# A change to a kernel

A Trainium2 kernel in Tile. Each change is traced through the code before it is run; then its result is given, and at the end why.

## The inputs

From the reference program:

~~~python
D_MODEL = 1024
BATCH = 1
SEQ = 512
DEPTH = 1
D_FF = 2816
MLSTM_HEADS = 4
MLSTM_DQK = 128
MLSTM_DV = 256
MLSTM_CHUNK = 64
CONV_WIDTH = 4
FOX_HEADS = 16
FOX_DH = 64
FOX_BLOCK = 128
N_MOD = 9
EPS = 1e-6
MLSTM_QK = MLSTM_HEADS * MLSTM_DQK
MLSTM_V = MLSTM_HEADS * MLSTM_DV
FOX_W = FOX_HEADS * FOX_DH
MIX_SPLITS = (MLSTM_QK, MLSTM_QK, MLSTM_V, MLSTM_V, MLSTM_HEADS, MLSTM_HEADS, FOX_W, FOX_W, FOX_W, FOX_HEADS, D_MODEL, D_MODEL)
MIX_WIDTH = 2 * MLSTM_QK + 2 * MLSTM_V + 2 * MLSTM_HEADS + 3 * FOX_W + FOX_HEADS + 2 * D_MODEL
kernel_name = "hybrid_mlstm_fox_macaron_adaln"
_drawn_inputs = setup_inputs
def setup_inputs(seed: int = 0) -> dict:
    key = jax.random.key(seed)
    ks = jax.random.split(key, 24)
    f32 = jnp.float32
    L = DEPTH
    D = D_MODEL
    def nrm(k, shape, scale):
        return jax.random.normal(k, shape, f32) * scale
    def gain(k, shape):
        return 1.0 + 0.05 * jax.random.normal(k, shape, f32)
    offs = _mix_offsets()
    b_mix = nrm(ks[9], (L, MIX_WIDTH), 0.02)
    b_mix = b_mix.at[:, offs[5]:offs[6]].add(jnp.linspace(3.0, 6.0, MLSTM_HEADS))
    b_mix = b_mix.at[:, offs[9]:offs[10]].add(jnp.linspace(2.0, 7.0, FOX_HEADS))
    return {
        "x": nrm(ks[0], (BATCH, SEQ, D), 1.0),
        "c": nrm(ks[1], (BATCH, D), 1.0),
        "w_ada": nrm(ks[2], (L, D, N_MOD * D), 0.5 * D ** -0.5),
        "b_ada": nrm(ks[3], (L, N_MOD * D), 0.02),
        "ffn1_norm_g": gain(ks[4], (L, D)),
        "ffn1_w_in": nrm(ks[5], (L, D, 2 * D_FF), D ** -0.5),
        "ffn1_w_out": nrm(ks[6], (L, D_FF, D), D_FF ** -0.5),
        "mix_norm_g": gain(ks[7], (L, D)),
        "w_mix": nrm(ks[8], (L, D, MIX_WIDTH), D ** -0.5),
        "b_mix": b_mix,
        "conv_w": nrm(ks[10], (L, CONV_WIDTH, 2 * MLSTM_QK), CONV_WIDTH ** -0.5),
        "conv_b": nrm(ks[11], (L, 2 * MLSTM_QK), 0.02),
        "mlstm_norm_g": gain(ks[12], (L, MLSTM_HEADS, MLSTM_DV)),
        "fox_q_norm_g": gain(ks[13], (L, FOX_HEADS, FOX_DH)),
        "fox_k_norm_g": gain(ks[14], (L, FOX_HEADS, FOX_DH)),
        "w_branch_a": nrm(ks[15], (L, MLSTM_V, D), MLSTM_V ** -0.5),
        "w_branch_b": nrm(ks[16], (L, FOX_W, D), FOX_W ** -0.5),
        "w_out": nrm(ks[17], (L, D, D), D ** -0.5),
        "ffn2_norm_g": gain(ks[18], (L, D)),
        "ffn2_w_in": nrm(ks[19], (L, D, 2 * D_FF), D ** -0.5),
        "ffn2_w_out": nrm(ks[20], (L, D_FF, D), D_FF ** -0.5),
    }
def setup_inputs(seed=0):
    import zlib
    import numpy as np
    out = dict(_drawn_inputs(seed))
    spreads = {}
    factors = {'b_ada': 3.69,
     'ffn1_norm_g': 7.629,
     'mix_norm_g': 8.0,
     'conv_b': 64.0,
     'mlstm_norm_g': 44.7,
     'fox_q_norm_g': 8.0,
     'fox_k_norm_g': 8.0,
     'ffn2_norm_g': 7.689,
     'conv_w': 3.448}
    for name, (base, spread) in spreads.items():
        noise = np.random.default_rng([zlib.crc32(name.encode()), seed]).standard_normal(out[name].shape)
        drawn = base * np.exp(spread * noise) if base else spread * noise
        out[name] = __import__('jax').numpy.asarray(drawn.astype(out[name].dtype))
    for name, factor in factors.items():
        out[name] = (out[name] * factor).astype(out[name].dtype)
    return out
~~~

## The kernel

This version passes the check below. Parts that the changes do not touch are left out, as marked.

~~~python
from contextlib import ExitStack
import concourse.bass as bass
from concourse import mybir
from concourse.masks import make_identity
F32 = mybir.dt.float32
F32R = mybir.dt.float32r
I32 = mybir.dt.int32
AF = mybir.ActivationFunctionType
ALU = mybir.AluOpType
AX = mybir.AxisListType
PSUM = bass.MemoryType.PSUM
DRAM = bass.MemoryType.DRAM
P = 128
T = 512
NT = 4
D = 1024
NK = 8
FF = 2816
NJ = 22
EPS = 1e-6
# ... lines 21 to 28 stand in the diff
MUL, ADD, SUB, MAX, MIN = ALU.mult, ALU.add, ALU.subtract, ALU.max, ALU.min
class Layer:
    def __init__(self, tc, es, A, out, dbg=None):
        self.tc, self.nc, self.es, self.A, self.out = tc, tc.nc, es, A, out
        self.dbg = dbg or {}
        pool = lambda name, **k: es.enter_context(tc.tile_pool(name=name, **k))
        self.cp = pool("const", bufs=1)
# ... lines 36 to 38 left out
        self.sp = pool("small", bufs=4)
        self.pg = pool("pg", bufs=4, space=PSUM)
        self.pt = pool("pt", bufs=4, space=PSUM)
        self.dp = pool("scr", bufs=1, space=DRAM)
        self.n = 0
    def nm(self, s):
        self.n += 1
        return f"{s}_{self.n}"
# ... lines 47 to 49 left out
    def raw(self, shape, dmas):
        t = self.wp.tile(shape, F32, name=self.nm("raw"), tag="raw", bufs=3)
# ... lines 52 to 54 left out
    def split(self, src, shape):
        nc = self.nc
        hi = self.wp.tile(shape, F32R, name=self.nm("wh"), tag="wh", bufs=4)
        lo = self.wp.tile(shape, F32R, name=self.nm("wl"), tag="wl", bufs=4)
        nc.scalar.activation(hi, src, AF.Copy)
        nc.vector.tensor_tensor(lo, src, hi, op=SUB)
        return hi, lo
    def w_stat(self, w, c0):
        sh = [P, NK, P]
        r = self.raw(sh, [(lambda t: t, w[:, c0:c0 + P].rearrange("(k p) n -> p k n", p=P))])
        return self.split(r, sh)
    def w_mov(self, w, r0, c0):
        sh = [P, 2, 512]
        r = self.raw(sh, [(lambda t: t, w[r0:r0 + 2 * P, c0:c0 + 512].rearrange("(k p) n -> p k n", p=P))])
        return self.split(r, sh)
    def mm3(self, ps, lh, ll, rh, rl, start, stop):
        mm = self.nc.tensor.matmul
        mm(ps, lh, rh, start=start, stop=False)
        mm(ps, lh, rl, start=False, stop=False)
        mm(ps, ll, rh, start=False, stop=stop)
    def gbank(self, shape=(P, 512)):
        return self.pg.tile(list(shape), F32, name=self.nm("g"), tag="g")
    def tbank(self, shape=(P, 512)):
        return self.pt.tile(list(shape), F32, name=self.nm("t"), tag="t")
    def rsqrt(self, v, n):
        nc, sp = self.nc, self.sp
        y = sp.tile([P, n], F32, name=self.nm("rq"), tag=f"rq{n}", bufs=4)
        t = sp.tile([P, n], F32, name=self.nm("rt"), tag=f"rt{n}", bufs=2)
        V = nc.vector
        V.tensor_scalar(y.bitcast(I32), v.bitcast(I32), 1, None, op0=ALU.logical_shift_right)
        V.tensor_scalar(y.bitcast(I32), y.bitcast(I32), -1, 0x5F3759DF, op0=MUL, op1=ADD)
        for _ in range(3):
            if n == 1:
                V.tensor_scalar(t, y, y, v, op0=MUL, op1=MUL)
            else:
                V.tensor_tensor(t, y, y, op=MUL)
                V.tensor_tensor(t, t, v, op=MUL)
            V.tensor_scalar(t, t, -0.5, 1.5, op0=MUL, op1=ADD)
            V.tensor_tensor(y, t, y, op=MUL)
# ... lines 94 to 107 stand in the diff
        put(R_CB, row(A["conv_b"]))
        put(R_QK, row(bm[:, 0:1024]))
        put(R_GG, row(bm[:, GA:GA + 2048]))
        put(R_MG, A["mlstm_norm_g"][0].rearrange("h (r p) -> (h r) p", p=P))
        put(R_FQ, A["fox_q_norm_g"][0].rearrange("(r h) p -> r (h p)", h=2))
        put(R_FK, A["fox_k_norm_g"][0].rearrange("(r h) p -> r (h p)", h=2))
        put(R_OM, row(bm[:, OM:OM + 1024]))
# ... lines 115 to 121 stand in the diff
        nc.gpsimd.memset(self.one, 1.0)
        self.oneR = cp.tile([P, 1], F32R, name="oneR")
        nc.scalar.activation(self.oneR, self.one, AF.Copy)
        self.mod_d = self.dp.tile([9, D], F32, name="mod_d")
# ... lines 126 to 139 stand in the diff
    def x_load(self, src):
        for tb in range(NT):
            for h in range(2):
                self.nc.sync.dma_start(self.x[tb][h], src[tb * P:(tb + 1) * P, h * 512:(h + 1) * 512])
    def u_tiles(self):
        self.uh = [self.up.tile([P, T], F32R, name=self.nm("uh"), tag=f"uh{k}") for k in range(NK)]
        self.ul = [self.up.tile([P, T], F32R, name=self.nm("ul"), tag=f"ul{k}") for k in range(NK)]
    def xnorm(self, tb, pool, in_place=False):
        nc, sp = self.nc, self.sp
        xn = pool.tile([P, 2, 512], F32, name=self.nm("xn"), tag="xn", bufs=2)
        ss = sp.tile([P, 2], F32, name=self.nm("ss"), tag="ss")
        v = sp.tile([P, 1], F32, name=self.nm("v"), tag="v")
        for h in range(2):
            nc.scalar.activation(xn[:, h, :], self.x[tb][h], AF.Square, accum_out=ss[:, h:h + 1])
        nc.vector.tensor_tensor(v, ss[:, 0:1], ss[:, 1:2], op=ADD)
        nc.vector.tensor_scalar(v, v, 1.0 / D, EPS, op0=MUL, op1=ADD)
        r = self.rsqrt(v, 1)
# ... lines 157 to 168 stand in the diff
        self.u_tiles()
        for hf in range(2):
            xn = [self.xnorm(2 * hf + i, pool) for i in range(2)]
            for k2 in range(NK // 2):
                b = self.tbank()
                for kk in range(2):
                    for i in range(2):
                        k = 2 * k2 + kk
                        nc.tensor.transpose(b[:, kk * 256 + i * P:kk * 256 + (i + 1) * P],
                                            xn[i][k // 4][:, k % 4 * P:(k % 4 + 1) * P], self.ident)
                for kk in range(2):
# ... lines 180 to 188 stand in the diff
        nc, A = self.nc, self.A
        acc = pool.tile([P, D], F32, name=self.nm("acc"), tag="xn", bufs=2)
        br = pool.tile([1, D], F32, name=self.nm("br"), tag="xn", bufs=2)
        for k in range(NK):
            r = self.raw([P, D], [(lambda t: t, A["w_ada"][0, k * P:(k + 1) * P, v * D:(v + 1) * D])])
            if k == 0:
                nc.sync.dma_start(br, A["b_ada"][:, v * D:(v + 1) * D])
                nc.vector.tensor_scalar(acc, r, self.ccol[:, 0:1], None, op0=MUL)
            else:
                nc.vector.scalar_tensor_tensor(acc, r, self.ccol[:, k:k + 1], acc, op0=MUL, op1=ADD)
            if k == NK - 1:
                hi, lo = self.split(acc, [P, D])
                for h in range(2):
                    b = bank()
                    s = slice(h * 512, (h + 1) * 512)
                    nc.tensor.matmul(b[0:1, :], self.oneR, hi[:, s], start=True, stop=False)
                    nc.tensor.matmul(b[0:1, :], self.oneR, lo[:, s], start=False, stop=True)
                    nc.vector.tensor_tensor(br[:, s], b[0:1, :], br[:, s], op=ADD)
                nc.sync.dma_start(self.mod_d[v:v + 1, :], br)
            yield
    def mod_cols(self, v, gain):
        nc, sp, cp = self.nc, self.sp, self.cp
        r = sp.tile([16, P], F32, name=self.nm("mr"), tag="mr", bufs=1)
        nc.sync.dma_start(r, self.mod_d[v:v + 2, :].rearrange("v (k p) -> (v k) p", p=P))
        b = self.tbank()
        nc.tensor.transpose(b[:, 0:16], r, self.ident[:16, :16])
        sh = cp.tile([P, NK], F32, name=f"sh{v}")
        G = cp.tile([P, NK], F32, name=f"G{v}")
        nc.vector.tensor_copy(sh, b[:, 0:NK])
        nc.vector.scalar_tensor_tensor(G, b[:, NK:2 * NK], 1.0, gain, op0=ADD, op1=MUL)
# ... lines 219 to 234 left out
    def ffn_in(self, w_in, j0, hp, tp, extra=None):
# ... lines 236 to 242 left out
    def ffn_in_halves(self, w_in, nj, hp, tp):
# ... lines 244 to 246 left out
        for h in range(2):
            for j in range(nj):
                c0, c1 = h * 256, (h + 1) * 256
# ... lines 250 to 252 left out
    def token_gemm(self, lhs, nk, w, half, done, tail=2, extra=None):
        nch = nk // 2
        bank = self.tbank if half == 0 else self.gbank
        ps = [bank() for _ in range(NT)]
        def step(tb, ch, wc):
            for k2 in range(2):
                k = 2 * ch + k2
                lh, ll = lhs(k)
                self.mm3(ps[tb], lh[:, tb * P:(tb + 1) * P], ll[:, tb * P:(tb + 1) * P],
                         wc[0][:, k2, :], wc[1][:, k2, :], k == 0, k == nk - 1)
# ... lines 263 to 269 left out
        for tb in range(NT):
# ... lines 271 to 273 left out
    def residual(self, factor, v, half, tp, final=False, ffn=True):
        nc = self.nc
        g = self.mod_bcast(v, half, tp)
        def done(tb, half, ps):
            s = slice(half * 512, (half + 1) * 512)
            t = tp.tile([P, 512], F32, name=self.nm("rs"), tag="t2", bufs=5 if ffn else 3)
            nc.vector.scalar_tensor_tensor(t, ps, factor, g, op0=MUL, op1=MUL)
            x = self.x[tb][half]
            nc.vector.tensor_tensor(x, x, t, op=ADD)
            if final:
                nc.sync.dma_start(self.out[0, tb * P:(tb + 1) * P, s], x)
        return done
    def start(self, hp, tp):
        nc, A, sp, cp = self.nc, self.A, self.sp, self.cp
# ... lines 288 to 291 left out
        xn = [self.xnorm(tb, tp, True) for tb in range(NT)]
        self.u_tiles()
        NJ0 = 3
        acc_ps = [self.gbank() for _ in range(4)] + [self.tbank() for _ in range(2)]
        cb = self.tbank()
        for k in range(NK):
            col = {}
            a = tp.tile([P, 2, P], F32, name=self.nm("ac"), tag="ac", bufs=2)
            for q in range(2):
# ... lines 301 to 304 left out
                for i in range(4):
                    cc = self.ccol[:, 4 * q + i:4 * q + i + 1]
                    if q + i == 0:
                        nc.vector.tensor_scalar(a, r[:, i], cc, None, op0=MUL)
                    else:
                        nc.vector.scalar_tensor_tensor(a, r[:, i], cc, a, op0=MUL, op1=ADD)
            for v in range(2):
# ... lines 312 to 320 stand in the diff
                                w_in[k * P:(k + 1) * P, i * FF:i * FF + NJ0 * P]) for i in range(2)])
            wh, wl = self.split(wr, sh)
# ... lines 323 to 329 stand in the diff
                    self.mm3(acc_ps[2 * j + i], wh[:, i, s], wl[:, i, s], self.uh[k], self.ul[k], k == 0, k == NK - 1)
        self.x_tiles()
# ... lines 332 to 337 stand in the diff
        w = A["w_mix"][0]
        sh = [P, NK, 96]
        r = self.wp.tile(sh, F32, name="rawg", tag="raw", bufs=3)
        nc.gpsimd.memset(r, 0.0)
        for c, o, n in ((0, IG, 4), (32, FG, 4), (64, FFG, 16)):
            nc.sync.dma_start(r[:, :, c:c + n], w[:, o:o + n].rearrange("(k p) n -> p k n", p=P))
        ps = self.gbank()
        self.gemm_stat(ps, self.split(r, sh), 0, T)
        t = lambda n, p=96: mp.tile([p, T], F32, name=n, tag=n, bufs=1)
        zf, e, l, F = t("gz"), t("ge"), t("gl"), t("gF")
        nc.vector.tensor_scalar(zf, ps[:96, :], self.gbias, None, op0=ADD)
        nc.scalar.activation(e, zf, AF.Abs)
        nc.scalar.activation(e, e, AF.Exp, scale=-1.0)
        nc.scalar.activation(l, e, AF.Ln, bias=1.0)
        nc.vector.scalar_tensor_tensor(l, zf, 0.0, l, op0=MIN, op1=SUB)
        nc.gpsimd.memset(e, 0.0)
        nc.vector.tensor_tensor_scan(F, l, e, 0.0, op0=ADD, op1=ADD)
        fs, M, gm = t("gfs", 4), t("gM", 4), t("ggm", 64)
        nc.gpsimd.memset(gm, 0.0)
        nc.scalar.activation(fs, F[32:36, :], AF.Copy)
        nc.vector.tensor_tensor(gm[0:4, :], zf[0:4, :], fs, op=SUB)
        nc.vector.tensor_tensor_scan(M, gm[0:4, :], gm[0:4, :], 0.0, op0=MAX, op1=MAX)
        nc.vector.tensor_tensor(fs, fs, M, op=ADD)
        nc.scalar.activation(gm[32:36, :], fs, AF.Exp, scale=-1.0)
        b = self.tbank()
        for tb in range(NT):
            nc.tensor.transpose(b[:, tb * 64:(tb + 1) * 64], gm[:, tb * P:(tb + 1) * P], self.ident[:64, :64])
        self.gcol = yp.tile([P, NT, 64], F32, name="gcol")
        nc.vector.tensor_copy(self.gcol, b[:, 0:256].rearrange("p (b c) -> p b c", b=NT))
        af = t("gaf", 80)
        nc.scalar.activation(af[64:80, :], F[64:80, :], AF.Copy, scale=-8.0)
# ... lines 369 to 372 left out
    def qk_conv(self, m, ps, ap, tp):
        nc, ca = self.nc, self.colA
        z = tp.tile([P, T + 4], F32, name=self.nm("cz"), tag="cz", bufs=2)
        y = tp.tile([P, T], F32, name=self.nm("cy"), tag="cy", bufs=2)
        nc.gpsimd.memset(z[:, 0:3], 0.0)
        nc.scalar.activation(z[:, 3:3 + T], ps, AF.Identity, bias=ca[:, R_QK + m:R_QK + m + 1])
        cw = lambda j: ca[:, R_CW + 8 * j + m:R_CW + 8 * j + m + 1]
        nc.vector.tensor_scalar(y, z[:, 0:T], cw(0), ca[:, R_CB + m:R_CB + m + 1], op0=MUL, op1=ADD)
        for j in range(1, 4):
            nc.vector.scalar_tensor_tensor(y, z[:, j:j + T], cw(j), y, op0=MUL, op1=ADD)
        nc.scalar.activation(y, y, AF.Silu)
        hi = ap.tile([P, T], F32R, name=self.nm("qkh"), tag="qk", bufs=16)
        lo = ap.tile([P, T], F32R, name=self.nm("qkl"), tag="qk", bufs=16)
        nc.scalar.activation(hi, y, AF.Copy)
        nc.vector.tensor_tensor(lo, y, hi, op=SUB)
        self.qk[m] = (hi, lo)
    def bias_bcast(self, pieces, ip):
        t = ip.tile([P, 512], F32, name=self.nm("bb"), tag="bb", bufs=1)
        c = 0
        for o, n in pieces:
            self.nc.sync.dma_start(t[:, c:c + n], self.A["b_mix"][0:1, o:o + n].to_broadcast([P, n]))
            c += n
# ... lines 395 to 415 stand in the diff
        vt = []
        for i in range(2):
            pair = [ap.tile([P, NT, 258], F32R, name=self.nm("vm"), tag="vm", bufs=6) for _ in range(2)]
            nc.scalar.activation(pair[0][:, :, 256:258], self.onz, AF.Copy)
            nc.scalar.activation(pair[1][:, :, 256:258], self.onz, AF.Copy, scale=0.0)
            vt.append(pair)
        def done(tb, ps):
            f = ip.tile([P, 512], F32, name=self.nm("vf"), tag="t2", bufs=3)
            nc.vector.tensor_tensor(f, ps, bb, op=ADD)
            for i in range(2):
                hi, lo = vt[i]
                s = slice(i * 256, (i + 1) * 256)
                nc.scalar.activation(hi[:, tb, 0:256], f[:, s], AF.Copy)
                nc.vector.tensor_tensor(lo[:, tb, 0:256], f[:, s], hi[:, tb, 0:256], op=SUB)
        def mk(ch):
            def make():
# ... lines 432 to 443 stand in the diff
        b4 = lambda t: t.rearrange("p (b t) -> p b t", b=NT)
        nc.gpsimd.tensor_tensor(b4(Mm), b4(Mb), self.maskM[:, None, :].to_broadcast([P, NT, P]), op=ADD)
        W = ip.tile([P, 1280], F32, name=self.nm("W"), tag="p6", bufs=5)
        Wh = ip.tile([P, 1280], F32R, name=self.nm("Wh"), tag="p6", bufs=5)
        Wl = ip.tile([P, 1280], F32R, name=self.nm("Wl"), tag="p6", bufs=5)
        for sb in range(NT):
            c0 = sb * P
            w = T - c0
            wd = max(w, 256)
            ps = self.tbank()
            s = slice(c0, c0 + P)
            self.mm3(ps[:, T - wd:], kh[:, s], kl[:, s], qh[:, T - wd:], ql[:, T - wd:], True, True)
            g = self.gcol[:, sb, h:h + 1]
            o = W_OFF[sb]
            nc.scalar.activation(W[:, o:o + P], Mm[:, s], AF.Exp, scale=-1.0, bias=g)
            if w > P:
                nc.scalar.activation(W[:, o + P:o + w], Mb[:, c0 + P:], AF.Exp, scale=-1.0, bias=g)
            ws = slice(o, o + w)
# ... lines 462 to 472 stand in the diff
                self.mm3(ps[:, :258], Wh[:, o:o + P], Wl[:, o:o + P], vh[:, sb, :], vl[:, sb, :], sb == 0, sb == tb)
            d = sp.tile([P, 1], F32, name=self.nm("d"), tag="d", bufs=4)
            nc.vector.tensor_scalar(d, ps[:, 256:257], -1.0, self.gcol[:, tb, 32 + h:33 + h], op0=MUL, op1=MAX)
            nc.vector.tensor_tensor(d, d, ps[:, 256:257], op=MAX)
            nc.vector.reciprocal(d, d)
            hn = h2[:, tb % 2, :]
            nc.vector.tensor_scalar(hn, ps[:, 0:256], d, None, op0=MUL)
            j = ip.tile([P, 256], F32, name=self.nm("hj"), tag="t2", bufs=3)
            nc.scalar.activation(j, hn, AF.Square, accum_out=ss[:, tb:tb + 1])
            hs.append(hn)
        v = sp.tile([P, NT], F32, name=self.nm("hv"), tag="hv", bufs=2)
# ... lines 484 to 492 stand in the diff
        tok = [ip.tile([P, 512], F32, name=self.nm("tk"), tag="tok", bufs=4) for _ in range(NT)]
        ss = sp.tile([P, NT, 8], F32, name=self.nm("fs"), tag="fs", bufs=2)
        def done(tb, ps):
            nc.vector.tensor_tensor(tok[tb], ps, bb, op=ADD)
            j = ip.tile([P, 512], F32, name=self.nm("fj"), tag="t2", bufs=3)
            nc.scalar.activation(j, tok[tb], AF.Square)
            nc.vector.tensor_reduce(ss[:, tb, :], j.rearrange("p (h d) -> p h d", h=8), AX.X, ADD)
        def mk(ch):
            def make():
                sh = [P, 2, 512]
                rows = w[ch * 256:(ch + 1) * 256]
                r = self.raw(sh, [(lambda t, i=i: t[:, :, i * 256:(i + 1) * 256],
                                   rows[:, c + o:c + o + 256].rearrange("(k p) n -> p k n", p=P))
                                  for i, c in enumerate((QF, KF))])
# ... lines 507 to 534 stand in the diff
            f = ip.tile([P, 256], F32, name=self.nm("vg"), tag="t2", bufs=3)
            nc.vector.tensor_tensor(f, ps[:, :256], bv[:, :256], op=ADD)
            for pr in range(2):
                f2 = f[:, pr * P:(pr + 1) * P].rearrange("p (h d) -> p h d", h=2)
                nc.scalar.activation(vt[pr][:, tb, :, 0:64], f2, AF.Copy)
                nc.gpsimd.tensor_tensor(vt[pr][:, tb, :, 64:P], f2, vt[pr][:, tb, :, 0:64], op=SUB)
        def mkv(ch):
            def make():
                sh = [P, 4, 256]
                r = self.raw(sh, [(lambda t: t, w[ch * 512:(ch + 1) * 512, VF + o:VF + o + 256]
                                   .rearrange("(k p) n -> p k n", p=P))])
# ... lines 546 to 558 stand in the diff
        Am = ip.tile([P, T], F32, name=self.nm("Am"), tag="bc", bufs=4)
        b4 = lambda t: t.rearrange("p (b t) -> p b t", b=NT)
        nc.gpsimd.tensor_tensor(b4(Am), b4(A0), self.maskF[:, None, :].to_broadcast([P, NT, P]), op=ADD)
        S = ip.tile([P, 1280], F32, name=self.nm("S"), tag="p6", bufs=5)
        mn = sp.tile([P, NT, 2], F32, name=self.nm("mn"), tag="mn", bufs=4)
        sm = sp.tile([P, NT], F32, name=self.nm("sm"), tag="sm", bufs=4)
        for qb in range(NT):
            w = max(256, (qb + 1) * P)
            s = slice(qb * P, (qb + 1) * P)
            ps = self.tbank()
            self.mm3(ps[:, :w], qh[rows, s], ql[rows, s], kh[rows, :w], kl[rows, :w], True, True)
            o = P_OFF[qb]
            nc.vector.tensor_tensor_reduce(out=S[:, o + qb * P:o + (qb + 1) * P], in0=ps[:, s], in1=Am[:, s],
                                           scale=-0.125, scalar=3e38, op0=ADD, op1=MIN, accum_out=mn[:, qb, 0:1])
            m = mn[:, qb, 0:1]
            if qb:
                nc.vector.tensor_tensor_reduce(out=S[:, o:o + qb * P], in0=ps[:, :qb * P], in1=A0[:, :qb * P],
                                               scale=-0.125, scalar=m, op0=ADD, op1=MIN, accum_out=mn[:, qb, 1:2])
# ... lines 577 to 586 stand in the diff
        nc.scalar.activation(Pl[:, 512:640], self.ident, AF.Copy, scale=0.0)
        def evac(b, n, o):
            nc.scalar.activation(Ph[:, o:o + n], b[:, :n], AF.Copy)
            nc.vector.tensor_tensor(Pl[:, o:o + n], b[:, :n], Ph[:, o:o + n], op=SUB)
        tr = lambda b, c, qb, kb: nc.tensor.transpose(b[:, c:c + P], S[:, P_OFF[qb] + kb * P:P_OFF[qb] + (kb + 1) * P], self.ident)
        b = self.tbank()
        for qb in range(NT):
            tr(b, qb * P, qb, 0)
        evac(b, 512, 0)
        b = self.tbank()
        tr(b, 0, 3, 3)
        for qb in range(1, NT):
            tr(b, qb * P, qb, 1)
        evac(b, 512, 640)
        b = self.tbank()
# ... lines 602 to 607 stand in the diff
        for kb, o, q0 in blk:
            for Px in (Ph, Pl):
                n += 1
                nc.tensor.matmul(po[:, q0:], vt[pr][:, kb, i % 2, :], Px[:, o:o + T - q0], start=n == 1, stop=n == 8)
        tmp = ip.tile([P, T], F32, name=self.nm("yt"), tag="t2", bufs=3)
        ot = slice(64 - hb, 128 - hb)
        nc.scalar.activation(tmp[rows, :], po[ot, :], AF.Copy)
        nc.vector.tensor_tensor(self.yb[2 * g + pr][rows, :], po[rows, :], tmp[rows, :], op=ADD)
# ... lines 616 to 622 stand in the diff
        ht = ip.tile([P, NT, P], F32, name=self.nm("ht"), tag="tok", bufs=4)
        nc.sync.dma_start(ht, self.h_d[:, m * P:(m + 1) * P].rearrange("(b p) n -> p b n", p=P))
        b = self.tbank()
        for tb in range(NT):
            nc.tensor.transpose(b[:, tb * P:(tb + 1) * P], ht[:, tb, :], self.ident)
# ... lines 628 to 633 stand in the diff
        self.gemm_stat(ps, self.w_stat(A["w_mix"][0], (GA, GB)[i] + m * P), 0, T)
        sg = bp.tile([P, T], F32, name=self.nm("sg"), tag="sg", bufs=2)
        nc.scalar.activation(sg, ps, AF.Sigmoid, bias=self.colA[:, R_GG + 8 * i + m:R_GG + 8 * i + m + 1])
        ps = self.gbank()
        wh, wl = self.w_stat(A[("w_branch_a", "w_branch_b")[i]][0], m * P)
        for k in range(NK):
            self.mm3(ps, wh[:, k, :], wl[:, k, :], self.y[k][0], self.y[k][1], k == 0, k == NK - 1)
        dst = sg if dst is None else dst
        nc.vector.tensor_tensor(dst, ps, sg, op=MUL)
        return dst
    def split_y(self, ys, bp):
        nc = self.nc
        self.y = []
        for y in ys:
            hi = bp.tile([P, T], F32R, name=self.nm("yh"), tag="yh", bufs=8)
            lo = bp.tile([P, T], F32R, name=self.nm("yl"), tag="yl", bufs=8)
            nc.scalar.activation(hi, y, AF.Copy)
            nc.vector.tensor_tensor(lo, y, hi, op=SUB)
            self.y.append((hi, lo))
    def run(self):
        nc, tc, A = self.nc, self.tc, self.A
        gain = lambda r: self.colA[:, r:r + NK]
        self.x_d = self.dp.tile([T, D], F32, name="x_d")
        self.h_d = self.dp.tile([T, D], F32, name="h_d")
        with tc.tile_pool(name="f1t", bufs=1) as tp:
            self.consts(tp)
            with tc.tile_pool(name="f1h", bufs=1) as hp:
                self.h_tiles(hp)
                j0 = self.start(hp, tp)
                ada = (s for v in (2, 3, 4) for s in self.ada_row(v, tp, self.gbank))
# ... lines 664 to 684 left out
            for k in range(NK):
                self.dump(f"u2_{k}", self.uh[k].bitcast(F32))
        ys = ExitStack()
        yp = ys.enter_context(tc.tile_pool(name="y", bufs=1))
        self.ya = [None] * NK
        self.yb = [self.xp.tile([P, T], F32, name=f"yb{m}", tag=f"x{m}") for m in range(NK)]
        self.qk = [None] * 8
        w_mix = A["w_mix"][0]
        with tc.tile_pool(name="gates", bufs=1) as mp:
            ws = [self.w_stat(w_mix, m * P) for m in range(4)]
            pp = [self.gbank() for _ in range(4)]
            for h in range(2):
                for m in range(4):
                    self.gemm_stat(pp[m], ws[m], h * 256, (h + 1) * 256)
            for m in range(4):
                self.qk_conv(m, pp[m], yp, mp)
            self.gates(mp, yp)
            for m in range(4, 8):
                ps = self.gbank()
                self.gemm_stat(ps, self.w_stat(w_mix, m * P), 0, T)
                self.qk_conv(m, ps, yp, mp)
        with tc.tile_pool(name="att", bufs=1) as ip:
            self.maskM = ip.tile([P, P], F32, name="maskM")
            self.maskF = ip.tile([P, P], F32, name="maskF")
            for t, fill, sgn in ((self.maskM, BIG, 1), (self.maskF, -BIG, -1)):
                nc.gpsimd.memset(t, 0.0)
                nc.gpsimd.affine_select(t, t, pattern=[[sgn, P]], compare_op=ALU.is_ge, fill=fill,
                                        base=0, channel_multiplier=-sgn)
            self.onz = ip.tile([P, NT, 2], F32, name="onz")
            nc.gpsimd.memset(self.onz[:, :, 0:1], 1.0)
# ... lines 715 to 736 stand in the diff
        with tc.tile_pool(name="br", bufs=1) as bp:
            self.mh = [bp.tile([P, T], F32R, name=f"mh{m}") for m in range(NK)]
            self.ml = [bp.tile([P, T], F32R, name=f"ml{m}") for m in range(NK)]
            self.split_y(self.ya, bp)
            ta = []
            for m in range(NK):
                ta.append(self.branch(m, 0, bp, yp.tile([P, T], F32, name=self.nm("ta"), tag="qk", bufs=16)))
            self.split_y(self.yb, bp)
            for m in range(NK):
                t = self.branch(m, 1, bp, None)
                nc.gpsimd.tensor_tensor(t, t, ta[m], op=ADD)
                nc.scalar.activation(self.mh[m], t, AF.Copy)
                nc.vector.tensor_tensor(self.ml[m], t, self.mh[m], op=SUB)
# ... lines 750 to 752 left out
            self.token_gemm(lhs, NK, A["w_out"][0], 0, self.residual(1.0, 5, 0, bp, ffn=False))
            G3, sh3 = self.mod_cols(6, gain(R_N3))
            self.token_gemm(lhs, NK, A["w_out"][0], 1, self.residual(1.0, 5, 1, bp, ffn=False))
        ys.close()
        with tc.tile_pool(name="f2t", bufs=1) as tp, tc.tile_pool(name="f2h", bufs=1) as hp:
            self.norm_phase(tp, G3, sh3)
            for k in range(NK):
                self.dump(f"u3_{k}", self.uh[k].bitcast(F32))
            self.h_tiles(hp)
            self.ffn_in_halves(A["ffn2_w_in"][0], 2, hp, tp)
            self.ffn_in(A["ffn2_w_in"][0], 2, hp, tp)
            lhs = lambda k: (self.hh[k], self.hl[k])
            self.token_gemm(lhs, NJ, A["ffn2_w_out"][0], 0, self.residual(0.5, 8, 0, tp, True))
# ... lines 766 to 769 left out
def hybrid_layer_kernel(tc, A, out, dbg=None):
    with ExitStack() as es:
        Layer(tc, es, A, out, dbg).run()
def kernel(**inputs):
# ... lines 774 to 778 left out
    arrays, A = {}, {}
    for name in _INS:
        a = np.ascontiguousarray(inputs[name])
        arrays[f"in_{name}_dram"] = a
        A[name] = nc.dram_tensor(f"in_{name}_dram", a.shape, mybir.dt.from_np(a.dtype), kind="ExternalInput").ap()
# ... lines 784 to 788 left out
~~~

## The check

Each version is built for the chip and then run in the instruction-level simulator with its race detector on. The run must end, and the outputs must be finite and agree with the reference within bounds. A version can fail by a data race, a semaphore race, a deadlock, NaN or inf, wrong values, a read of memory that it has not written, or a refusal by the build. The simulator fills memory that was never written with NaN and refuses most reads of bytes that still belong to an earlier tile. Tile gives a tile its slot at its first write; tiles of one tag take their slots in the order in which the code first writes them, while other ready work may be reordered; a deadlock over slots is found when the kernel is built. The race detector takes semaphore waits and drains, with what follows from them, as order. Queue order serves between TensorE's matmuls and transposes, except in the row-tile case below; on another engine it does not order a compute instruction's write after an earlier compute instruction's read, whatever the distance. It also counts as data races, when nothing orders them, two engines on one PSUM bank and 32-partition quadrant, reads included; two matmuls from different row tiles of one tiling mode into one bank and quadrant; and two Pool instructions in which different Q7 cores both read or both write the same 16 partitions, the cores being counted from each operand's start partition. A wait on an engine's compute instruction covers its earlier compute instructions. Most reads of SBUF or PSUM bytes last written under another tensor's name are refused, padding included.

## Change 1, to the kernel above

~~~diff
--- before.py
+++ after.py
@@ -21,8 +21,8 @@
 BIG = 1e30
 QM, KM, VM, OM, IG, FG, QF, KF, VF, FFG, GA, GB = (
     0, 512, 1024, 2048, 3072, 3076, 3080, 4104, 5128, 6152, 6168, 7192)
-R_C, R_N1, R_N2, R_N3, R_CW, R_CB, R_QK, R_GG, R_MG, R_FQ, R_FK, R_OM = (
-    0, 8, 16, 24, 32, 64, 72, 80, 96, 104, 112, 120)
+R_N2, R_N3, R_CW, R_CB, R_QK, R_GG, R_MG, R_FQ, R_FK, R_OM = 0, 8, 16, 48, 56, 64, 80, 88, 96, 104
+NROW = 112
 W_OFF = (0, 512, 896, 1152)
 P_OFF = (0, 128, 384, 768)
 PT_OFF = (0, 768, 1152, 512)
@@ -94,14 +94,13 @@
         return y
     def consts(self, tp):
         nc, cp, A = self.nc, self.cp, self.A
+        row = lambda ap: ap.rearrange("o (r p) -> (o r) p", p=P)
+        bm = A["b_mix"]
+        self.rowsC = tp.tile([32, P], F32, name="rowsC")
+        for r, ap in ((0, row(A["c"])), (8, row(A["ffn1_norm_g"])), (16, row(A["b_ada"][:, 0:2048]))):
+            nc.scalar.dma_start(self.rowsC[r:r + ap.shape[0], :], ap)
         self.rowsA = tp.tile([P, P], F32, name="rowsA")
-        row = lambda ap: ap.rearrange("o (r p) -> (o r) p", p=P)
-        put = lambda r, ap: nc.scalar.dma_start(self.rowsA[r:r + ap.shape[0], :], ap)
-        bm = A["b_mix"]
-        put(R_C, row(A["c"]))
-        put(R_N1, row(A["ffn1_norm_g"]))
-        self.rowsB = tp.tile([16, P], F32, name="rowsB")
-        nc.scalar.dma_start(self.rowsB, row(A["b_ada"][:, 0:2048]))
+        put = lambda r, ap: nc.gpsimd.dma_start(self.rowsA[r:r + ap.shape[0], :], ap)
         put(R_N2, row(A["mix_norm_g"]))
         put(R_N3, row(A["ffn2_norm_g"]))
         put(R_CW, A["conv_w"][0].rearrange("j (m p) -> (j m) p", p=P))
@@ -115,7 +114,7 @@
         self.gbias = cp.tile([96, 1], F32, name="gbias")
         nc.gpsimd.memset(self.gbias, 0.0)
         for r, o, n in ((0, IG, 4), (32, FG, 4), (64, FFG, 16)):
-            nc.scalar.dma_start(self.gbias[r:r + n, :], bm[0, o:o + n].unsqueeze(1))
+            nc.gpsimd.dma_start(self.gbias[r:r + n, :], bm[0, o:o + n].unsqueeze(1))
         self.ident = cp.tile([P, P], F32, name="ident")
         make_identity(nc, self.ident)
         self.one = cp.tile([P, 1], F32, name="one")
@@ -126,14 +125,17 @@
     def cols(self):
         nc, cp = self.nc, self.cp
         b = self.tbank()
-        nc.tensor.transpose(b[:, 0:P], self.rowsA, self.ident)
-        self.colA = cp.tile([P, P], F32, name="colA")
-        nc.vector.tensor_copy(self.colA, b[:, 0:P])
-        nc.tensor.transpose(b[:, P:P + 16], self.rowsB, self.ident[:16, :16])
-        self.colB = cp.tile([P, 16], F32, name="colB")
-        nc.vector.tensor_copy(self.colB, b[:, P:P + 16])
+        nc.tensor.transpose(b[:, 0:32], self.rowsC, self.ident[:32, :32])
+        self.colC = cp.tile([P, 32], F32, name="colC")
+        nc.vector.tensor_copy(self.colC, b[:, 0:32])
         self.ccol = cp.tile([P, NK], F32, name="ccol")
-        nc.scalar.activation(self.ccol, self.colA[:, R_C:R_C + NK], AF.Silu)
+        nc.scalar.activation(self.ccol, b[:, 0:NK], AF.Silu)
+    def cols_rest(self):
+        nc, cp = self.nc, self.cp
+        b = self.tbank()
+        nc.tensor.transpose(b[:, 0:NROW], self.rowsA[:NROW, :], self.ident[:NROW, :NROW])
+        self.colA = cp.tile([P, NROW], F32, name="colA")
+        nc.vector.tensor_copy(self.colA, b[:, 0:NROW])
     def x_tiles(self):
         self.x = [[self.xp.tile([P, 512], F32, name=self.nm("x"), tag=f"x{2 * tb + h}") for h in range(2)]
                   for tb in range(NT)]
@@ -157,12 +159,15 @@
         for h in range(2):
             nc.vector.tensor_scalar(self.x[tb][h] if in_place else xn[:, h, :], self.x[tb][h], r, None, op0=MUL)
         return self.x[tb] if in_place else [xn[:, h, :] for h in range(2)]
-    def u_from(self, ps, k, c0, w, G, sh, pool):
+    def u_from(self, ps, k, c0, w, G, sh, pool, start=False):
         nc = self.nc
         uf = pool.tile([P, 512], F32, name=self.nm("uf"), tag="t2", bufs=5)
-        nc.vector.tensor_scalar(uf[:, :w], ps, G, sh, op0=MUL, op1=ADD)
+        if start:
+            nc.scalar.activation(uf[:, :w], ps, AF.Identity, scale=G, bias=sh)
+        else:
+            nc.vector.tensor_scalar(uf[:, :w], ps, G, sh, op0=MUL, op1=ADD)
         nc.scalar.activation(self.uh[k][:, c0:c0 + w], ps, AF.Identity, scale=G, bias=sh)
-        (nc.gpsimd if k % 2 else nc.vector).tensor_tensor(
+        (nc.gpsimd if k % 2 or start else nc.vector).tensor_tensor(
             self.ul[k][:, c0:c0 + w], uf[:, :w], self.uh[k][:, c0:c0 + w], op=SUB)
     def norm_phase(self, pool, G, sh):
         nc = self.nc
@@ -180,9 +185,9 @@
                     k = 2 * k2 + kk
                     self.u_from(b[:, kk * 256:(kk + 1) * 256], k, hf * 256, 256,
                                 G[:, k:k + 1], sh[:, k:k + 1], pool)
-    def gemm_stat(self, ps, w, c0, c1):
+    def gemm_stat(self, ps, w, c0, c1, ks=range(NK)):
         wh, wl = w
-        for k in range(NK):
+        for k in ks:
             self.mm3(ps[:wh.shape[2], c0:c1], wh[:, k, :], wl[:, k, :],
                      self.uh[k][:, c0:c1], self.ul[k][:, c0:c1], k == 0, k == NK - 1)
     def ada_row(self, v, pool, bank):
@@ -312,9 +317,9 @@
                 c = cb[:, 2 * k + v:2 * k + v + 1]
                 nc.tensor.matmul(c, a[:, v, :], self.one, start=True, stop=True)
                 m = sp.tile([P, 1], F32, name=self.nm("m"), tag="m", bufs=4)
-                nc.vector.tensor_tensor(m, c, self.colB[:, v * NK + k:v * NK + k + 1], op=ADD)
+                nc.vector.tensor_tensor(m, c, self.colC[:, 16 + v * NK + k:17 + v * NK + k], op=ADD)
                 if v:
-                    nc.vector.scalar_tensor_tensor(m, m, 1.0, self.colA[:, R_N1 + k:R_N1 + k + 1], op0=ADD, op1=MUL)
+                    nc.vector.scalar_tensor_tensor(m, m, 1.0, self.colC[:, 8 + k:9 + k], op0=ADD, op1=MUL)
                 col[v] = m
             sh = [P, 2, NJ0 * P]
             wr = self.raw(sh, [(lambda t, i=i: t[:, i, :],
@@ -323,7 +328,7 @@
             b = self.tbank()
             for tb in range(NT):
                 nc.tensor.transpose(b[:, tb * P:(tb + 1) * P], xn[tb][k // 4][:, k % 4 * P:(k % 4 + 1) * P], self.ident)
-            self.u_from(b, k, 0, T, col[1], col[0], tp)
+            self.u_from(b, k, 0, T, col[1], col[0], tp, True)
             for j in range(NJ0):
                 for i in range(2):
                     s = slice(j * P, (j + 1) * P)
@@ -332,6 +337,7 @@
         self.x_load(A["x"][0])
         for j in range(NJ0):
             self.ffn_h(acc_ps[2 * j], acc_ps[2 * j + 1], j, 0, T, hp, tp)
+        self.cols_rest()
         return NJ0
     def gates(self, mp, yp):
         nc, A, cp = self.nc, self.A, self.cp
@@ -395,21 +401,18 @@
         return t
     def u_gemm_tokens(self, chunks, width, done):
         ps = [self.gbank() for _ in range(NT)]
-        def step(tb, c):
-            wh, wl, k0, n = c
-            for i in range(n):
-                k = k0 + i
+        for n, make in enumerate(chunks):
+            wh, wl, k0, cnt = make()
+            for tb in range(NT):
                 s = slice(tb * P, (tb + 1) * P)
-                self.mm3(ps[tb][:, :width], self.uh[k][:, s], self.ul[k][:, s], wh[:, i, :], wl[:, i, :],
-                         k == 0, k == NK - 1)
-        for make in chunks[:-1]:
-            c = make()
-            for tb in range(NT):
-                step(tb, c)
-        c = chunks[-1]()
-        for tb in range(NT):
-            step(tb, c)
-            done(tb, ps[tb])
+                for i in range(cnt):
+                    k = k0 + i
+                    self.mm3(ps[tb][:, :width], self.uh[k][:, s], self.ul[k][:, s], wh[:, i, :], wl[:, i, :],
+                             k == 0, k == NK - 1)
+                if n == len(chunks) - 1:
+                    done(tb, ps[tb])
+                if tb % 2:
+                    yield
     def v_mlstm(self, half, ap, ip):
         nc, w = self.nc, self.A["w_mix"][0]
         bb = self.bias_bcast([(VM + half * 512, 512)], ip)
@@ -432,12 +435,11 @@
                 wh, wl = self.w_mov(w, ch * 256, VM + half * 512)
                 return wh, wl, 2 * ch, 2
             return make
-        self.u_gemm_tokens([mk(c) for c in range(4)], 512, done)
-        return vt
-    def mlstm(self, h, vt, ap, ip):
+        self.vt[2 * half:2 * half + 2] = vt
+        yield from self.u_gemm_tokens([mk(c) for c in range(4)], 512, done)
+    def mlstm_w(self, h, ip):
         nc, sp = self.nc, self.sp
         (qh, ql), (kh, kl) = self.qk[h], self.qk[4 + h]
-        vh, vl = vt
         Mb = ip.tile([P, T], F32, name=self.nm("Mb"), tag="bc", bufs=4)
         nc.sync.dma_start(Mb, self.M_d[h:h + 1, :].to_broadcast([P, T]))
         Mm = ip.tile([P, T], F32, name=self.nm("Mm"), tag="bc", bufs=4)
@@ -462,11 +464,15 @@
             nc.vector.scalar_tensor_tensor(W[:, ws], ps[:, c0:], float(P) ** -0.5, W[:, ws], op0=MUL, op1=MUL)
             nc.scalar.activation(Wh[:, ws], W[:, ws], AF.Copy)
             nc.vector.tensor_tensor(Wl[:, ws], W[:, ws], Wh[:, ws], op=SUB)
+        self.W[h] = (Wh, Wl)
+    def mlstm_h(self, h, ip):
+        nc, sp = self.nc, self.sp
+        (Wh, Wl), (vh, vl) = self.W[h], self.vt[h]
         ss = sp.tile([P, NT], F32, name=self.nm("hs"), tag="hs", bufs=2)
         hs = []
         for tb in range(NT):
             if tb % 2 == 0:
-                h2 = ip.tile([P, 2, 256], F32, name=self.nm("hn"), tag="tok", bufs=4)
+                h2 = ip.tile([P, 2, 256], F32, name=self.nm("hn"), tag="bc", bufs=4)
             ps = self.tbank()
             for sb in range(tb + 1):
                 o = W_OFF[sb] + (tb - sb) * P
@@ -484,9 +490,9 @@
         nc.vector.tensor_scalar(v, ss, 1.0 / 256, EPS, op0=MUL, op1=ADD)
         r = self.rsqrt(v, NT)
         for tb in range(NT):
-            nc.gpsimd.tensor_scalar(hs[tb], hs[tb], r[:, tb:tb + 1], None, op0=MUL)
+            nc.vector.tensor_scalar(hs[tb], hs[tb], r[:, tb:tb + 1], None, op0=MUL)
             nc.sync.dma_start(self.h_d[tb * P:(tb + 1) * P, h * 256:(h + 1) * 256], hs[tb])
-    def fox_qkv(self, g, ap, ip):
+    def fox_qkv(self, g, ip):
         nc, sp, w = self.nc, self.sp, self.A["w_mix"][0]
         o = g * 256
         bb = self.bias_bcast([(QF + o, 256), (KF + o, 256)], ip)
@@ -507,28 +513,13 @@
                 wh, wl = self.split(r, sh)
                 return wh, wl, 2 * ch, 2
             return make
-        self.u_gemm_tokens([mk(c) for c in range(4)], 512, done)
+        yield from self.u_gemm_tokens([mk(c) for c in range(4)], 512, done)
         v = sp.tile([P, NT * 8], F32, name=self.nm("fv"), tag="fv", bufs=2)
         nc.vector.tensor_scalar(v, ss.rearrange("p b h -> p (b h)"), 1.0 / 64, EPS, op0=MUL, op1=ADD)
         r = self.rsqrt(v, NT * 8)
         for tb in range(NT):
             t3 = tok[tb].rearrange("p (h d) -> p h d", h=8)
             nc.gpsimd.tensor_tensor(t3, t3, r[:, tb * 8:(tb + 1) * 8].unsqueeze(2).to_broadcast([P, 8, 64]), op=MUL)
-        qk = []
-        for pr in range(2):
-            d = []
-            for i, R in ((0, R_FQ), (1, R_FK)):
-                c = i * 256 + pr * P
-                b = self.tbank()
-                for tb in range(NT):
-                    nc.tensor.transpose(b[:, tb * P:(tb + 1) * P], tok[tb][:, c:c + P], self.ident)
-                gc = self.colA[:, R + 2 * g + pr:R + 2 * g + pr + 1]
-                hi = ap.tile([P, T], F32R, name=self.nm("fh"), tag="qk", bufs=16)
-                lo = ap.tile([P, T], F32R, name=self.nm("fl"), tag="qk", bufs=16)
-                nc.scalar.activation(hi, b, AF.Copy, scale=gc)
-                nc.vector.scalar_tensor_tensor(lo, b, gc, hi, op0=MUL, op1=SUB)
-                d.append((hi, lo))
-            qk.append(d)
         bv = self.bias_bcast([(VF + o, 256)], ip)
         vt = [ip.tile([P, NT, 2, P], F32R, name=self.nm("fvt"), tag="vm", bufs=6) for _ in range(2)]
         def donev(tb, ps):
@@ -546,13 +537,32 @@
                 wh, wl = self.split(r, sh)
                 return wh, wl, 4 * ch, 4
             return make
-        self.u_gemm_tokens([mkv(c) for c in range(2)], 256, donev)
-        return qk, vt
-    def fox_head(self, g, i, qk, vt, ip):
+        self.fx[g] = (tok, vt)
+        yield from self.u_gemm_tokens([mkv(c) for c in range(2)], 256, donev)
+    def fox_t(self, g, ap):
+        nc = self.nc
+        tok, vt = self.fx[g]
+        qk = []
+        for pr in range(2):
+            d = []
+            for i, R in ((0, R_FQ), (1, R_FK)):
+                c = i * 256 + pr * P
+                b = self.tbank()
+                for tb in range(NT):
+                    nc.tensor.transpose(b[:, tb * P:(tb + 1) * P], tok[tb][:, c:c + P], self.ident)
+                gc = self.colA[:, R + 2 * g + pr:R + 2 * g + pr + 1]
+                hi = ap.tile([P, T], F32R, name=self.nm("fh"), tag="qk", bufs=16)
+                lo = ap.tile([P, T], F32R, name=self.nm("fl"), tag="qk", bufs=16)
+                nc.scalar.activation(hi, b, AF.Copy, scale=gc)
+                nc.vector.scalar_tensor_tensor(lo, b, gc, hi, op0=MUL, op1=SUB)
+                d.append((hi, lo))
+            qk.append(d)
+        self.fx[g] = (qk, vt)
+    def fox_s(self, h, ip):
         nc, sp = self.nc, self.sp
-        h = 4 * g + i
+        g, i = h // 4, h % 4
         pr, hb = i // 2, (i % 2) * 64
-        (qh, ql), (kh, kl) = qk[pr]
+        (qh, ql), (kh, kl) = self.fx[g][0][pr]
         rows = slice(hb, hb + 64)
         A0 = ip.tile([P, T], F32, name=self.nm("A0"), tag="bc", bufs=4)
         nc.sync.dma_start(A0, self.A_d[h:h + 1, :].to_broadcast([P, T]))
@@ -577,10 +587,14 @@
                 m = mn[:, qb, 1:2]
             ws = slice(o, o + (qb + 1) * P)
             nc.scalar.activation(S[:, ws], S[:, ws], AF.Exp, scale=-1.0, bias=m, accum_out=sm[:, qb:qb + 1])
+        self.S[h] = (S, sm)
+    def fox_p(self, h, ip):
+        nc = self.nc
+        S, sm = self.S[h]
         nc.vector.reciprocal(sm, sm)
         for qb in range(NT):
             ws = slice(P_OFF[qb], P_OFF[qb] + (qb + 1) * P)
-            nc.gpsimd.tensor_scalar(S[:, ws], S[:, ws], sm[:, qb:qb + 1], None, op0=MUL)
+            nc.vector.tensor_scalar(S[:, ws], S[:, ws], sm[:, qb:qb + 1], None, op0=MUL)
         Ph = ip.tile([P, 1408], F32R, name=self.nm("Ph"), tag="p6", bufs=5)
         Pl = ip.tile([P, 1408], F32R, name=self.nm("Pl"), tag="p6", bufs=5)
         nc.scalar.activation(Ph[:, 512:640], self.ident, AF.Copy, scale=0.0)
@@ -602,6 +616,14 @@
         for qb in range(2, NT):
             tr(b, (qb - 2) * P, qb, 2)
         evac(b, 256, 1152)
+        self.S[h] = (Ph, Pl)
+    def fox_o(self, h, ip):
+        nc = self.nc
+        g, i = h // 4, h % 4
+        pr, hb = i // 2, (i % 2) * 64
+        rows = slice(hb, hb + 64)
+        vt = self.fx[g][1]
+        Ph, Pl = self.S[h]
         po = self.tbank()
         blk = ((0, 0, 0), (1, 768, P), (2, 1152, 256), (3, 512, 256))
         n = 0
@@ -616,7 +638,10 @@
     def y_a(self, m, ap, ip):
         nc = self.nc
         ps = self.gbank()
-        self.gemm_stat(ps, self.w_stat(self.A["w_mix"][0], OM + m * P), 0, T)
+        w = self.w_stat(self.A["w_mix"][0], OM + m * P)
+        self.gemm_stat(ps, w, 0, T, range(0, 4))
+        yield
+        self.gemm_stat(ps, w, 0, T, range(4, 8))
         th = ip.tile([P, T], F32, name=self.nm("th"), tag="t2", bufs=3)
         nc.scalar.activation(th, ps, AF.Tanh, scale=0.5, bias=self.hom[:, m:m + 1])
         nc.gpsimd.tensor_scalar(th, th, 0.5, 0.5, op0=MUL, op1=ADD)
@@ -628,6 +653,7 @@
         ya = ap.tile([P, T], F32, name=self.nm("ya"), tag="qk", bufs=16)
         nc.vector.scalar_tensor_tensor(ya, b, self.colA[:, R_MG + m:R_MG + m + 1], th, op0=MUL, op1=MUL)
         self.ya[m] = ya
+        yield
     def branch(self, m, i, bp, dst):
         nc, A = self.nc, self.A
         ps = self.gbank()
@@ -715,22 +741,32 @@
             nc.gpsimd.memset(self.onz[:, :, 1:2], 0.0)
             self.hom = ip.tile([P, NK], F32, name="hom")
             nc.vector.tensor_scalar(self.hom, self.colA[:, R_OM:R_OM + NK], 0.5, None, op0=MUL)
-            va = self.v_mlstm(0, ip, ip)
-            self.mlstm(0, va[0], yp, ip)
-            self.mlstm(1, va[1], yp, ip)
-            vb = self.v_mlstm(1, ip, ip)
-            self.mlstm(2, vb[0], yp, ip)
-            self.mlstm(3, vb[1], yp, ip)
-            nxt = self.fox_qkv(0, yp, ip)
-            for g in range(4):
-                cur = nxt
-                for i in range(4):
-                    self.fox_head(g, i, *cur, ip)
-                if g < 3:
-                    nxt = self.fox_qkv(g + 1, yp, ip)
-                else:
-                    for m in range(NK):
-                        self.y_a(m, yp, ip)
+            self.vt, self.W, self.fx, self.S = [None] * 4, {}, {}, {}
+            def advance(gen, n):
+                for _ in range(n):
+                    next(gen, None)
+            advance(self.v_mlstm(0, ip, ip), 99)
+            for h0, n, fill in ((0, 2, self.v_mlstm(1, ip, ip)), (2, 3, self.fox_qkv(0, ip))):
+                for f, h in ((self.mlstm_w, h0), (self.mlstm_w, h0 + 1), (self.mlstm_h, h0), (self.mlstm_h, h0 + 1)):
+                    f(h, ip)
+                    advance(fill, n)
+                advance(fill, 99)
+            for n in range(18):
+                if n % 4 == 0 and n < 16:
+                    advance(fill, 99)
+                    g = n // 4
+                    self.fox_t(g, yp)
+                    fill = self.fox_qkv(g + 1, ip) if g < 3 else (s for m in range(NK) for s in self.y_a(m, yp, ip))
+                if 1 <= n < 17:
+                    self.fox_p(n - 1, ip)
+                    advance(fill, 1)
+                if n >= 2:
+                    self.fox_o(n - 2, ip)
+                    advance(fill, 1)
+                if n < 16:
+                    self.fox_s(n, ip)
+                    advance(fill, 1)
+            advance(fill, 99)
             for m in range(NK):
                 self.dump(f"ya_{m}", self.ya[m])
                 self.dump(f"yb_{m}", self.yb[m])
~~~

### Trace

1. The hunks, in order.
 - Constants: R_C and R_N1 go, the row offsets shift, and NROW=112 is added.
 - `consts`: adds `rowsC` [32,P], loaded from ACT. `rowsA` and `gbias` loads move to the Pool queue.
 - `cols`/`cols_rest`: `colC` [P,32], `ccol` from PSUM, and a late `colA` [P,112].
 - `u_from`: a `start` path on ACT plus Pool.
 - `gemm_stat`: `ks`.
 - `start`: reads `colC`, and ends with `cols_rest`.
 - `u_gemm_tokens`, `v_mlstm`, `fox_qkv`, `y_a` become generators.
 - `mlstm` splits into `_w`/`_h`, and `h2` moves from tag `tok` to `bc`. `fox_head` splits into `_s`/`_p`/`_o`, and `fox_t` is cut out of `fox_qkv`. Two Pool scalings move to VectorE.
 - `run`: a software pipeline over tags vm, p6, bc, qk, tok, t2, bb, pg and pt.

2. Row table. R_N2 0–7, R_N3 8–15, R_CW 16–47 (4×8 rows), R_CB 48–55, R_QK 56–63, R_GG 64–79 (2048/128=16), R_MG 80–87, R_FQ 88–95, R_FK 96–103, R_OM 104–111. The end is 112 = NROW. Every row of `self.rowsA[:NROW, :]` is written by one of the DMAs, and rows 112–127, never written, are never read, since only `[:NROW]` is transposed.

3. `rowsC`: c fills 0–7, ffn1 gain 8–15, b_ada's 2048 values 16–31, so all 32 rows are written before `transpose(b[:, 0:32], self.rowsC, self.ident[:32, :32])`. Columns match: `16 + v * NK + k` reaches 16 for v=0,k=0 and 31 for v=1,k=7; `8 + k` stays within 8–15. `ccol` takes `b[:, 0:NK]`, which is c. ACT and VectorE both read that bank; the Trainium skill's PSUM page counts two reads as a collision, but both are of one tile `b`, and Tile serializes two engines on one bank within a tensor.

4. Is `colA` read before `cols_rest`? The printed reads inside `start` are now `colC`. The first later printed reader is `qk_conv` or a `gain(...)` argument, evaluated after `start` returns. `rowsA` lies in `f1t`, still open then. The lines left out of `start` are not visible. The bank for `cols_rest` comes after `ffn_h` has consumed acc_ps, so pt's four slots (two accumulators, cb, one working) drain.

5. `u_from(..., True)`: ACT reads PSUM with [P,1] scale and bias and writes fp32 `uf`; `uh` is the same expression in F32R; Pool subtracts SBUF from SBUF. No Pool operand is in PSUM, and all start at partition 0, so each core keeps to its own 16 partitions. The residual is still value minus rounded value.

6. Generator step counts. `if tb % 2: yield` gives two steps per chunk: `v_mlstm` has 8, `fox_qkv` 8+4=12, `y_a` 2 each, 16 in all. First fill: 2×4=8 steps, so the `done` calls fall in steps 7 and 8, after `mlstm_h(1)`. Second fill: 3×4=12. Fox: three advances per n over four n's, 12. The closing `advance(fill, 99)` covers any rest, and `next(gen, None)` tolerates exhaustion. `self.vt[2 * half:2 * half + 2] = vt` runs on the first step, and all four entries exist before `mlstm_h(2)`.

7. Tag vm, 6 slots. Tiles 1–4 belong to half 0. Half 1 writes its `onz` columns on its first step, just after `mlstm_w(0)`: tiles 5 and 6 get slots, while tile 7 must await a free slot, such as that of tile 1 or 2, both last read in `mlstm_h(0)`, which is later in code order. Is that a cycle? `mlstm_h(0)` needs W[0], vt[0], bc, t2, d and tbank slots, none held by tiles 7 or 8. The blocked ACT write is not ready, and other ready work may go ahead. The next users of tiles 7 and 8 are the `done` calls, coded after both `mlstm_h(0)` and `mlstm_h(1)`, so no `t2` tile first written earlier waits on them. There is no cycle. Fox g0's tiles 9 and 10 take the slots of 3 and 4, free after `mlstm_h(1)`. Later at most three pairs live: fx[g], fx[g+1], and a retiring pair.

8. Tag p6, 5 slots. W0,Wh0,Wl0,W1,Wh1 fill them; Wl1 takes W0's slot, and W0's last read is inside `mlstm_w(0)`. W2 follows W1; Wh2 and Wl2 follow `mlstm_h(0)`. Fox n=2: `fox_p(1)` meets S1,Ph0,Pl0 live and adds Ph1,Pl1, five; then `fox_o(0)` frees two before `fox_s(2)`. n=16 runs p(15), o(14) without s; n=17 only o(15). It fits throughout.

9. Tag bc, 4 slots: Mb0,Mm0,Mb1,Mm1, then h2 pairs follow heads 0 and 1's masks, all consumed in `mlstm_w`. `hs` holds four halves of two h2 tiles, released by their DMAs to `h_d`. Shape [P,2,256] is 512 floats, as before. Tag tok: four fox tiles, freed by `fox_t(g)` before the next fill is created; `ht` begins only after `fox_t(3)`.

10. Tag qk, 16 slots: all eight pairs are last read in `mlstm_w(3)`, before `fox_t(0)` writes 8. `fox_t(1)` takes the other 8 at n=4, and `fox_t(2)` at n=8 follows `fox_s(3)`. The eight `ya` tiles take group 2's slots, whose last reader is `fox_s(11)` at n=11. No writer is needed by the reader it waits for.

11. PSUM. A fill holds four pg banks across yields, while the heads use only pt; `y_a` holds one pg bank across its first yield, with start at k=0 and stop at k=7 once each over `range(0, 4)` and `range(4, 8)`. Do fox heads' row tiles (partitions 0–63 and 64–127) meet in one bank? Each `ps` is its own tile, and its bank returns only after VectorE has read it, so a wait separates them.

12. Names after the splits: `fox_o` rebuilds g, i, pr, hb and rows and reads `self.fx[g][1]`, which `fox_t` preserves for groups still in flight; `fox_p` needs only S and sm, with sm's four slots outlasting one trip. bb (1 slot): `bv` is written after the q/k `done` reads. The moved VectorE scalings take SBUF tiles with [P,1] scalars, which is legal; their DMA or PE readers are cross-engine, so Tile adds the waits.

13. Weighing: no fault was found. The riskiest new access is vm tile 7's early `onz` write, whose slot frees only in `mlstm_h(0)`. It closes because `mlstm_h(0)` depends on nothing behind that write and `done(tb, ps[tb])` comes after both `mlstm_h` calls. A remaining doubt is the builder's handling of that blocked write and the lines left out. The forecast is a pass.

Verdict before the run: it passes the check (chance of passing: 83 in 100).

### Result

The version passed the check.

## Why change 1 passed

A near version deadlocked:

~~~text
DeadlockException: Deadlock detected!
Tile A0_937_5226 (needed by I-5227, InstDMACopy from kernel.py::568) is waiting for a slot of tag 'bc' of pool 'att' (bufs=4); all of that tag's slots are held by A0_888_4997, A0_915_5102, Am_889_4999, Am_916_5104.
Tile hn_852_4769 (needed by I-4778, InstTensorScalarPtr from kernel.py::485) is waiting for a slot of tag 'tok' of pool 'att' (bufs=4); all of that tag's slots are held by tk_786_4426, tk_787_4427, tk_788_4428, tk_789_4429.
Tile bb_897_5031 (needed by I-5032, InstDMACopy from kernel.py::399) is waiting for a slot of tag 'bb' of pool 'att' (bufs=1); all of that tag's slots are held by bb_841_4730.
[cut]
~~~

From that version to this one:

~~~diff
--- before.py
+++ after.py
@@ -473,5 +473,5 @@
         for tb in range(NT):
             if tb % 2 == 0:
-                h2 = ip.tile([P, 2, 256], F32, name=self.nm("hn"), tag="tok", bufs=4)
+                h2 = ip.tile([P, 2, 256], F32, name=self.nm("hn"), tag="bc", bufs=4)
             ps = self.tbank()
             for sb in range(tb + 1):
~~~

The easiest place to break is `mlstm_h(3)`, which runs while `fox_qkv(0)` is part-way through. That fill advances three steps after each call. Its q/k `done` calls fall in steps 7 and 8, straight after `mlstm_h(2)`, so all four `tk` tiles of tag `tok` are written before `mlstm_h(3)`. Their last readers are the transposes in `fox_t(0)`, coded after `mlstm_h(3)`.

In the near version `h2` also used `tok`. The message shows an `hn` tile waiting for a slot while four `tk` tiles hold all of them. Likely it is head 3's first pair, since head 2's precede the `tk` tiles. The likely rest of the cycle: head 3's four `ps` tiles fill `pt` (bufs=4), each needing its `hn` write, and `fox_t(0)`'s `b = self.tbank()` comes behind them. The `bb` and `A0` waits are likely consequences.

The passing line `tag="bc", bufs=4` breaks this. In `bc`, head 3's pairs come after masks already consumed in `mlstm_w` and after head 2's pairs, which leave by DMA to `h_d`. The fox `A0`/`Am` tiles come later in code order. The deciding rule is the check's: a tag's tiles are first written in code order, so the readers that free a waiting tile's slot must not themselves wait, through any pool, for work behind that tile; vm tile 7 waits for a later reader too, and passes because `mlstm_h(0)` does not.

The trace in hindsight. The forecast was right. Step 9 decided it: it placed `h2` in `bc` and left `tok` to the fox tiles, but did not say that `mlstm_h(3)` meets live `tk` tiles, nor test the pairs against the later `A0`/`Am` tiles. Step 13 instead named vm tile 7 as the riskiest access.

Step 6 is false in "three advances per n over four n's, 12": n=0 makes one advance and n=1 two, so group 1's fill gets 1+2+3+3 = 9 there, and the `advance(fill, 99)` at n=4 finishes it. Step 10 is also wrong that all eight pairs are last read in `mlstm_w(3)`: only head 3's two are, and the others are last read in earlier `mlstm_w` calls, which only frees their slots sooner.

The pass settles the doubt about the blocked vm write at build and the left-out lines of `start` for this check; it says nothing about the chip.

To carry over. When a producer is made a generator interleaved with other work, check for each pool tag they share whether the other work's tile is first written after the producer's tiles but before their last readers; list what those readers need in turn, such as PSUM slots.
